# A change to a kernel

A Trainium2 kernel in raw Bass. Each change is traced through the code before it is run; then its result is given, and at the end why.

## The inputs

From the reference program:

~~~python
D_MODEL = 1024
BATCH = 1
SEQ = 256
DEPTH = 2
CHUNK = 64
HEAD_DIM = 64
N_HEADS_ATTN = 8
N_IDX_HEADS = 4
IDX_DIM = 64
TOPK_MAX = 256
Q_BLOCK = 64
N_HEADS_RET = 4
N_HEADS_MLSTM = 4
CONV_WIDTH = 4
ROPE_THETA = 10000.0
N_EXPERTS = 16
N_GROUPS = 4
EXPERTS_PER_GROUP = N_EXPERTS // N_GROUPS
TOP_K_EXPERTS = 2
D_FF_EXPERT = 256
LN_EPS = 1e-5
MIX_ATTN = N_HEADS_ATTN * HEAD_DIM
MIX_RET = N_HEADS_RET * HEAD_DIM
MIX_MLSTM = N_HEADS_MLSTM * HEAD_DIM
D_MIX = MIX_ATTN + MIX_RET + MIX_MLSTM
DEEPNORM_ALPHA = (2.0 * DEPTH) ** 0.25
DEEPNORM_BETA = (8.0 * DEPTH) ** -0.25
SPLIT_SIZES = (
    MIX_ATTN, MIX_ATTN, MIX_ATTN,
    N_IDX_HEADS * IDX_DIM, IDX_DIM, N_IDX_HEADS,
    MIX_RET, MIX_RET, MIX_RET, MIX_RET,
    MIX_MLSTM, MIX_MLSTM, MIX_MLSTM, MIX_MLSTM,
    N_HEADS_MLSTM, N_HEADS_MLSTM,
)
IN_PROJ_WIDTH = sum(SPLIT_SIZES)
SPLIT_OFFSETS = tuple(int(v) for v in np.cumsum((0,) + SPLIT_SIZES)[:-1])
SPLIT_POINTS = SPLIT_OFFSETS[1:]
BLOCK = 128
def setup_inputs(seed=0):
    out = dict(first_inputs(seed))
    for name, value in second_inputs(seed + 1).items():
        if name != "x":
            out[name + "_2"] = value
    return out
def setup_inputs(seed=0):
    import zlib
    import numpy as np
    out = dict(_drawn_inputs(seed))
    spreads = {}
    factors = {'i_bias': 64.0,
     'conv_b': 4.193,
     'lam_k1_2': 5.04,
     'lam_q2_2': 3.417,
     'lam_k2_2': 3.135,
     'gmlp_ln_b_2': 5.255,
     'swa_sinks_2': 4.212,
     'g_ple_gate_2': 4.403}
    for name, (base, spread) in spreads.items():
        noise = np.random.default_rng([zlib.crc32(name.encode()), seed]).standard_normal(out[name].shape)
        drawn = base * np.exp(spread * noise) if base else spread * noise
        out[name] = __import__('jax').numpy.asarray(drawn.astype(out[name].dtype))
    for name, factor in factors.items():
        out[name] = (out[name] * factor).astype(out[name].dtype)
    return out
~~~

## The kernel

This version passes the check below. Parts that the changes do not touch are left out, as marked.

~~~python
from contextlib import ExitStack
import concourse.bass as bass
# ... lines 3 to 8 stand in the diff
AX = mybir.AxisListType
P = 128
D = 1024
SEQ = 256
TT = SEQ // P
KT = D // P
DEPTH = 2
HD = 64
HALF = HD // 2
N = 512
# ... lines 19 to 33 left out
NR = 4
NE = 16
NG = 4
EG = NE // NG
FE = 256
ADA = 6 * D // N
CONV = 4
# ... lines 41 to 46 left out
DFF = 2816
NF = DFF // FE
PLE = 256
# ... lines 50 to 52 left out
GS = 4
GW_MAX = 520
ARENA = 15400
SMALL = 640
DS = 2
ORDER = (
# ... lines 59 to 62 left out
ORDER_D = ([f"dn{e}" for e in range(NE)], [f"dn{e}" for e in range(NF)] + ["up"])
DMAS = ({f"ada{c}": 1 for c in range(ADA)} | {f"gu{e}": 2 for e in range(NE)},
# ... lines 65 to 107 left out
class Done:
    def __init__(self, sem, known):
        self.sem, self.known = sem, known
        self.block, self.l, self.n = None, None, 0
        self.marks, self.per, self.stride, self.first = {}, [0, 0], {}, 0
# ... lines 113 to 116 left out
        self.block, self.l, self.n = block, l, 0
    def end(self):
        self.per[self.block] = self.n
    def loop(self, name, n):
        self.inner, self.inner_n, self.inner_from = name, n, self.n
    def loop_end(self):
        step = self.n - self.inner_from
# ... lines 124 to 126 left out
    def step(self, name=None):
        self.n += 1
        if name is not None:
            self.also(name)
        return 1
    def also(self, name):
        assert (self.block, name) not in self.marks, name
        self.marks[self.block, name] = (self.n, self.inner)
# ... lines 135 to 137 left out
    def before(self, by):
# ... lines 139 to 145 left out
    def at(self, by, name, i=None):
        if not self.known:
            return 1
        n, inner = self.known["marks"][by.block, name]
        if by.block is None:
            return n
        v = by.l * self.known["per"][by.block] + (self.base(by.block) + n)
        return v if inner is None else v + i * self.known["stride"][inner]
    def counted(self):
        return {"marks": self.marks, "per": self.per, "stride": self.stride, "first": self.first}
class Ring:
    def __init__(self, sems, slots, orders, dmas):
        self.sems, self.slot, self.count, self.per = sems, {}, {}, []
        for b, order in enumerate(orders):
            total = [0] * slots
            for c, name in enumerate(order):
                s = c % slots
                total[s] += 16 * dmas[b].get(name, 1)
                self.slot[b, name], self.count[b, name] = s, total[s]
            self.per.append(total)
    def sem(self, by, name):
        return self.sems[self.slot[by.block, name]]
    def level(self, by, name, more=0):
        b, s = by.block, self.slot[by.block, name]
        first = DEPTH * self.per[0][s] if b else 0
        return by.l * self.per[b][s] + (first + self.count[b, name]) + more
def program(nc, ins, out, known):
    ctx = ExitStack()
# ... lines 174 to 187 stand in the diff
        rows = sb("rows", [P, 2, D])
        gb = sb("gb", [P, D])
        ones = sb("ones", [P, N])
        zeros = sb("zeros", [P, P])
        cosf = sb("cosf", [P, TT, HD])
        sinf = sb("sinf", [P, TT, HD])
# ... lines 194 to 213 stand in the diff
                a = a.rearrange("p (a b) -> p a b", a=shape[0])
            elif len(shape) == 3:
                a = a.rearrange("p (a b c) -> p a b c", a=shape[0], b=shape[1])
            return a
        s_used = [0]
        def sc(n):
            a = small[:, s_used[0]:s_used[0] + n]
            s_used[0] += n
            assert s_used[0] <= SMALL
            return a
        psum = ctx.enter_context(nc.psum_tensor("psum", [P, 8, N], F32))
        tensor_done, vector_done, scalar_done = sem("tensor_done"), sem("vector_done"), sem("scalar_done")
        g_landed = [sem(f"g_landed{i}") for i in range(GS)]
        d_landed = [sem(f"d_landed{i}") for i in range(DS)]
        start_loaded, params_loaded, rows_loaded = sem("start_loaded"), sem("params_loaded"), sem("rows_loaded")
        const_loaded, stored, waited = sem("const_loaded"), sem("stored"), sem("waited")
        known = known or {}
        T = Done(tensor_done, known.get("T"))
        V = Done(vector_done, known.get("V"))
        A = Done(scalar_done, known.get("A"))
        S = Done(None, known.get("S"))
        G = Ring(g_landed, GS, ORDER, DMAS)
        DN = Ring(d_landed, DS, ORDER_D, ({}, {}))
        def gslot(block, name):
# ... lines 238 to 243 stand in the diff
        def rows_count(by):
            b = by.block
            return by.l * (16 * ROWS[b]) + (16 * ROWS[b] + (DEPTH * 16 * ROWS[0] if b else 0))
        bank_of, on_bank = {}, {}
        turn = [0]
        def take(name, reader, bank=None, pair=False):
            if bank is None:
                bank = turn[0] + (turn[0] % 2 if pair else 0)
                bank %= 6
                turn[0] = (bank + (2 if pair else 1)) % 6
            banks = (bank, bank + 1) if pair else (bank,)
            for last in dict.fromkeys(on_bank[b] for b in banks if b in on_bank):
                pe.wait_ge(last[0].sem, last[0].at(T, *last[1:]))
                if pair:
                    pe.sem_inc(waited)
            for b in banks:
                on_bank[b] = (reader, ("read", name))
            bank_of[T.block, name] = (bank, pair)
            return psum[:, bank:bank + 2, :] if pair else psum[:, bank, :]
        def bank(E, name):
            b, pair = bank_of[E.block, name]
            return psum[:, b:b + 2, :] if pair else psum[:, b, :]
# ... lines 266 to 276 stand in the diff
        wT = roped.rearrange("p a n -> p (a n)")[:, 768:1536].rearrange("p (a n) -> p a n", a=2)
        hn = rel.rearrange("p a n -> p (a n)")[:, 0:N].rearrange("p (h d) -> p h d", h=8)
        sq = rel.rearrange("p a n -> p (a n)")[:, N:2 * N].rearrange("p (h d) -> p h d", h=8)
        acc = tmp
        grow = ex.rearrange("p a n -> p (a n)").rearrange("p (r n) -> p r n", r=6)
        restart()
        qT2, kT2, at2 = buf(3, SEQ), buf(3, SEQ), buf(2, SEQ)
# ... lines 284 to 297 stand in the diff
        st, agg, rstd = sc(12), sc(2 * TT), sc(2 * TT)
        hs, hv = sc(8), sc(8)
        gcol, den = sc(16), sc(NR)
        ibias, fbias = sc(1), sc(1)
        scores, biased, bmask, onehot, sel, gate = (sc(TT * NE) for _ in range(6))
# ... lines 303 to 310 left out
        block = ctx.enter_context(nc.Block())
# ... lines 312 to 320 left out
        def transposed_x(tag, src, reader):
            for g in range(KT // 2):
                ps = take((tag, g), reader)
# ... lines 324 to 328 left out
        def token_product(ps, t, w, n):
            for k in range(KT):
# ... lines 331 to 363 stand in the diff
                    pe.wait_ge(on_bank[b][0].sem, on_bank[b][0].at(T, *on_bank[b][1:]))
                    pe.sem_inc(waited)
                    del on_bank[b]
# ... lines 367 to 378 stand in the diff
                    e = 1 + j
                    before = (("hid", "loop", j - 1, 1), i) if j else (("hid", "loop", 3, 1), i - 1)
# ... lines 381 to 402 stand in the diff
                ps = take((tag, "S", s), V, pair=True)
                scores_of(ps, s).then_inc(tensor_done, T.step((tag, "S", s)))
            for s in range(min(2, n)):
                score_step(s)
            for s in range(n):
                pe.wait_ge(probs_src(s)[0].sem, probs_src(s)[0].at(T, *probs_src(s)[1:]))
                ps = take((tag, "PT", s), A)
# ... lines 410 to 421 left out
        def pe_first(l):
# ... lines 423 to 425 left out
            pe.wait_ge(vector_done, V.before(T))
            pe.wait_ge(scalar_done, A.before(T))
# ... lines 428 to 460 left out
                last.then_inc(tensor_done, T.step((name, "T", t)))
# ... lines 462 to 553 left out
            def ml_scores(h):
# ... lines 555 to 557 left out
                nc.tensor.matmul(ps[:, 0:SEQ], crows[0:NR, 4 + h, :], grow[0:NR, 3, :], start=True, stop=True).then_inc(tensor_done, T.step(("ml", "M", h)))
                ps = take(("ml", "S", h), V)
                transposed_scores(ps, qkT, h).then_inc(tensor_done, T.step(("ml", "S", h)))
# ... lines 561 to 563 left out
            for h in range(NR):
# ... lines 565 to 570 left out
                nc.tensor.matmul(o1[:, c:c + HD + 1], sT[:, h % 2, SEQ:384], mv[:, 1, h, :], start=False, stop=True).then_inc(tensor_done, T.step(("ml", "PV", h)))
# ... lines 572 to 575 left out
            pe.wait_ge(vector_done, V.at(T, "o_cat"))
            transposed_x("oT", o_cat, A)
            pe.wait_ge(scalar_done, A.at(T, ("oTc", KT // 2 - 1)))
            for h in range(2):
                pe.wait_ge(G.sem(T, f"wo{h}"), G.level(T, f"wo{h}"))
                for t in range(TT):
                    ps = take(("wo", t, h), V)
                    token_product(ps, t, gslot(0, f"wo{h}"), N).then_inc(tensor_done, T.step(("wo", t, h)))
            ada_columns("modf", range(6, 10), 7)
            ada_rows(2, 10)
# ... lines 586 to 599 stand in the diff
        def pe_second(l):
            T.begin(1, l)
            on_bank.clear()
            turn[0] = 0
            pe.wait_ge(vector_done, V.before(T))
            pe.wait_ge(scalar_done, A.before(T))
            pe.wait_ge(params_loaded, params_count(T))
            ps = take("gains", V)
# ... lines 608 to 620 left out
            pe.wait_ge(vector_done, V.at(T, ("hT", KT // 2 - 1)))
            def features(name, blocks):
                pe.wait_ge(G.sem(T, name), G.level(T, name))
# ... lines 624 to 682 left out
            pe_attention("win", WIN, win_scores, lambda s: (sm2[:, s % 2, :], 2 * TT), win_values,
                         lambda s: (A, ("win", "exp", s)), pT2,
                         {0: (("win", "O", 0), V, 6), WG: (("win", "O", 1), V, 7)})
            pe.wait_ge(vector_done, V.at(T, "o_cat"))
            transposed_x("oT", o_cat, A)
            pe.wait_ge(scalar_done, A.at(T, ("oTc", KT // 2 - 1)))
            for h in range(2):
                pe.wait_ge(G.sem(T, f"wo{h}"), G.level(T, f"wo{h}"))
                for t in range(TT):
                    ps = take(("wo", t, h), A)
# ... lines 693 to 703 stand in the diff
                for h in range(2):
                    ps = take(("e", t, h), A)
                    for k in range(PLE // P):
                        last = nc.tensor.matmul(ps, pTT[:, k, t * P:(t + 1) * P], dslot(1, "up")[:, k, h * N:(h + 1) * N],
                                                start=k == 0, stop=k == PLE // P - 1)
                    last.then_inc(tensor_done, T.step(("e", t, h)))
            pe.wait_ge(vector_done, V.at(T, ("xn", "ple")))
            transposed_x("xT3", o_cat, V)
            pe.wait_ge(vector_done, V.at(T, ("hT3", KT // 2 - 1)))
            for h in range(2):
                pe.wait_ge(G.sem(T, f"pg{h}"), G.level(T, f"pg{h}"))
                for t in range(TT):
                    ps = take(("pg", t, h), A)
                    token_product(ps, t, gslot(1, f"pg{h}"), N).then_inc(tensor_done, T.step(("pg", t, h)))
            T.end()
        @block.tensor
        def _(pe):
            pe.wait_ge(start_loaded, 16 * 8)
            nc.tensor.transpose(psum[:, 0, 0:KT], c8, ident[0:KT, 0:KT]).then_inc(tensor_done, T.step("c"))
# ... lines 723 to 730 left out
        def tt(o, a, b, op):
            return nc.vector.tensor_tensor(o, a, b, op)
# ... lines 733 to 782 left out
        def layer_norm(name):
# ... lines 784 to 795 left out
            for t in range(TT):
                ts(x[:, t, :], x[:, t, :], agg[:, 2 * t:2 * t + 1], rstd[:, TT + t:TT + t + 1], ALU.subtract, ALU.mult).then_inc(vector_done, V.step())
# ... lines 798 to 802 left out
        def modulated(tag, name, shift, scale):
            for g in range(KT // 2):
                dve.wait_ge(tensor_done, T.at(V, (tag, g)))
                ps = bank(V, (tag, g))
                for f in range(2):
                    k = 2 * g + f
# ... lines 809 to 835 stand in the diff
            dve.wait_ge(tensor_done, T.before(V))
            for c in range(4):
# ... lines 838 to 852 left out
                    dve.wait_ge(tensor_done, T.at(V, (slots[i - 3][0], "T", slots[i - 3][1])))
# ... lines 854 to 862 left out
            def top_k(t):
# ... lines 864 to 866 left out
                for h in range(NI):
                    prev = cblock[:, C1["vis"] + t * SEQ:C1["vis"] + t * SEQ + nk] if h == 0 else w
# ... lines 869 to 959 left out
            nc.vector.tensor_copy(gcol, ps[:, 0:16]).then_inc(vector_done, V.step(("read", "gcol")))
# ... lines 961 to 998 left out
            tt(hflat, hflat, mo, ALU.mult).then_inc(vector_done, V.step())
            dve.wait_ge(vector_done, V.now())
            head_norm("ml", 8, True)
            nc.vector.tensor_copy(o_cat[:, :, 768:1024], sq.rearrange("p (t h) d -> p t (h d)", t=TT)).then_inc(vector_done, V.step("o_cat"))
# ... lines 1003 to 1025 left out
            nc.vector.tensor_copy(mod[2], ps[:, 0:KT]).then_inc(vector_done, V.step())
            dve.wait_ge(vector_done, V.now())
            ts(mod[3], ps[:, KT:2 * KT], 1.0, None, ALU.add).then_inc(vector_done, V.step(("read", "modf")))
# ... lines 1029 to 1035 stand in the diff
            dve.wait_ge(vector_done, V.now())
            b4, pr = v3(biased, EG), v3(pairs, 6)
            tt(pr[:, :, 0:2], b4[:, :, 0:2], b4[:, :, 2:4], ALU.add).then_inc(vector_done, V.step())
# ... lines 1039 to 1082 left out
                dve.wait_ge(tensor_done, T.at(V, ("dn0", NE - 1) if t == 0 else ("dn1", NE - 1)))
# ... lines 1084 to 1116 left out
        def dve_second(l):
# ... lines 1118 to 1136 left out
            nc.vector.tensor_copy(gcols, ps[:, 0:3 * KT + GG]).then_inc(vector_done, V.step(("read", "gains")))
# ... lines 1138 to 1217 left out
            for s, (t, g) in enumerate(WIN):
# ... lines 1219 to 1223 left out
                for h in range(2):
                    stt(sm2[:, s % 2, h * SEQ:(h + 1) * SEQ], wd, -SWA_SLOPES[h * WG + g] / wscale, ps[:, h, 0:SEQ], ALU.mult, ALU.add).then_inc(vector_done, V.step(("read", ("win", "S", s)) if h else None))
                    dve.wait_ge(vector_done, V.now())
                vmax(nm2, sm2[:, s % 2, :].rearrange("p (h k) -> p h k", h=2)).then_inc(vector_done, V.step())
# ... lines 1228 to 1232 left out
                tt(dsum[:, c:c + WG + 1:WG], sk, msink, ALU.subtract).then_inc(vector_done, V.step())
# ... lines 1234 to 1236 left out
            def win_out(t):
# ... lines 1238 to 1242 left out
                dve.wait_ge(tensor_done, T.at(V, ("win", "PV", (t + 1) * WG - 1)))
                tt(o_cat[:, t, 640:1024].rearrange("p (h d) -> p h d", h=WH), bank(V, ("win", "O", t))[:, 0:WH * HD].rearrange("p (h d) -> p h d", h=WH), over(rinv[:, WH:2 * WH], WH, HD), ALU.mult).then_inc(vector_done, V.step(("read", ("win", "O", t))))
                dve.wait_ge(vector_done, V.now())
# ... lines 1246 to 1254 stand in the diff
            pre_norm("ple")
            gained("xT3", "hT3", 2 * KT)
            for h in range(2):
                for t in range(TT):
                    dve.wait_ge(scalar_done, A.at(V, ("sig", t, h)))
                    o = y2[:, t, h * N:(h + 1) * N]
# ... lines 1261 to 1267 left out
        def _(dve):
# ... lines 1269 to 1272 left out
            nc.vector.memset(cin, 0.0).then_inc(vector_done, V.step())
            dve.wait_ge(vector_done, V.now())
            nc.vector.memset(mv, 1.0).then_inc(vector_done, V.step())
# ... lines 1276 to 1305 left out
            tt(cact[:, :], cact[:, :], psum[:, 0, 0:KT], ALU.mult).then_inc(vector_done, V.step())
# ... lines 1307 to 1316 left out
                dve_second(l)
        def activate(o, a, f, **k):
# ... lines 1319 to 1343 stand in the diff
            act.wait_ge(scalar_done, A.now())
        def act_first(l):
            A.begin(0, l)
            act.wait_ge(vector_done, V.before(A))
            act.wait_ge(tensor_done, T.before(A))
            def rows_T(name, dst, blocks):
                for t in range(TT):
                    act.wait_ge(tensor_done, T.at(A, (name, "T", t)))
                    ps = bank(A, (name, "T", t))
                    copy(dst[:, 0:blocks, t * P:(t + 1) * P], ps[:, 0:blocks * P].rearrange("p (b n) -> p b n", b=blocks)).then_inc(scalar_done, A.step((name, "Tc", t)))
# ... lines 1354 to 1356 left out
            def relu(t):
# ... lines 1358 to 1362 left out
                for h in range(2):
                    activate(rel[:, 2 * h:2 * h + 2, 0:nk], ps[:, h, :].rearrange("p (i k) -> p i k", i=2)[:, :, 0:nk], ACT.Relu).then_inc(scalar_done, A.step(("rel", t) if h else None))
# ... lines 1365 to 1369 left out
            for t in range(TT):
                act.wait_ge(tensor_done, T.at(A, ("av", t)))
                ps = bank(A, ("av", t))
                copy(av[:, t, :], ps).then_inc(scalar_done, A.step(("av", t)))
# ... lines 1374 to 1408 left out
            activate(grow[0:NR, 5, :], grow[0:NR, 4, :], ACT.Exp, scale=-1.0).then_inc(scalar_done, A.step("erow"))
            act.wait_ge(scalar_done, A.now())
            for s, (t, i) in enumerate(ATT):
                nk = (t + 1) * P
                act.wait_ge(vector_done, V.at(A, ("att", "max", s)))
                for h in range(2):
                    o = sm[:, s % 2, h * nk:(h + 1) * nk]
                    c = t * NA + 2 * i + h
                    activate(o, o, ACT.Exp, bias=ngm[:, 2 * (s % 2) + h:2 * (s % 2) + h + 1], accum_out=rsum[:, c:c + 1]).then_inc(scalar_done, A.step(("att", "exp", s) if h else None))
# ... lines 1418 to 1423 left out
                copy(pT[:, s % 2, 0:n], ps[:, 0:n]).then_inc(scalar_done, A.step(("att", "pT", s)))
# ... lines 1425 to 1427 left out
            for h in range(NR):
                act.wait_ge(vector_done, V.at(A, ("ml", "arg", h)))
                activate(wT[:, h % 2, :], wT[:, h % 2, :], ACT.Exp).then_inc(scalar_done, A.step(("ml", "exp", h)))
                act.wait_ge(scalar_done, A.now())
            root_of("ml", hv)
            for g in range(KT // 2):
                act.wait_ge(tensor_done, T.at(A, ("oT", g)))
                ps = bank(A, ("oT", g))
                copy(hT[:, 2 * g:2 * g + 2, :].rearrange("p f n -> p (f n)"), ps).then_inc(scalar_done, A.step(("oTc", g)))
# ... lines 1437 to 1447 stand in the diff
            A.end()
        def sum_squares(name, src):
            for t in range(TT):
                activate(junk, src[:, t, :], ACT.Square, accum_out=agg[:, t:t + 1]).then_inc(scalar_done, A.step((name, "ss") if t else None))
                act.wait_ge(scalar_done, A.now())
            root_of(name, rstd[:, 0:TT])
        def act_second(l):
            A.begin(1, l)
            act.wait_ge(vector_done, V.before(A))
            act.wait_ge(tensor_done, T.before(A))
            act.wait_ge(vector_done, V.at(A, "lsum"))
            activate(lsum, lsum, ACT.Exp).then_inc(scalar_done, A.step("lexp"))
# ... lines 1460 to 1463 left out
            copy(wsT.rearrange("p g n -> p (g n)"), ps).then_inc(scalar_done, A.step("wsT"))
# ... lines 1465 to 1468 left out
            copy(pTT.rearrange("p k n -> p (k n)"), ps).then_inc(scalar_done, A.step("pT"))
            act.wait_ge(scalar_done, A.now())
            A.also(("read", "p"))
            def features(name, dst, blocks):
                for b in range(0, blocks, 2):
# ... lines 1474 to 1476 left out
                    copy(dst[:, b:b + n, :].rearrange("p f n -> p (f n)"), ps[:, 0:n * SEQ]).then_inc(scalar_done, A.step((name, "c", b // 2)))
# ... lines 1478 to 1500 left out
            def diff_exp(s):
                act.wait_ge(vector_done, V.at(A, ("diff", "max", s)))
                for c in range(2):
                    o = sm2[:, s % 2, c * SEQ:(c + 1) * SEQ]
                    k = 2 * (s % 2) + c
                    activate(o, o, ACT.Exp, bias=ngm[:, k:k + 1], scale=DQK ** -0.5, accum_out=rsum[:, k:k + 1]).then_inc(scalar_done, A.step(("diff", "exp", s) if c else None))
# ... lines 1507 to 1512 left out
            for t in range(TT):
                act.wait_ge(vector_done, V.at(A, ("diff", "var", t)))
                activate(hv[:, 0:DH], hv[:, 0:DH], ACT.Sqrt).then_inc(scalar_done, A.step(("diff", "sqrt", t)))
                act.wait_ge(scalar_done, A.now())
            for s, (t, g) in enumerate(WIN):
                act.wait_ge(vector_done, V.at(A, ("win", "max", s)))
                for h in range(2):
                    o = sm2[:, s % 2, h * SEQ:(h + 1) * SEQ]
                    k, c = 2 * (s % 2) + h, t * NA + h * WG + g
                    activate(o, o, ACT.Exp, bias=ngm[:, k:k + 1], scale=HD ** -0.5, accum_out=rsum[:, c:c + 1]).then_inc(scalar_done, A.step(("win", "exp", s) if h else None))
                    act.wait_ge(scalar_done, A.now())
                if g == WG - 1:
                    d = dsum[:, t * WH:(t + 1) * WH]
                    activate(d, d, ACT.Exp).then_inc(scalar_done, A.step(("win", "sink", t)))
                    act.wait_ge(scalar_done, A.now())
                probs_T("win", s, 2 * SEQ)
            for g in range(KT // 2):
                act.wait_ge(tensor_done, T.at(A, ("oT", g)))
                ps = bank(A, ("oT", g))
# ... lines 1532 to 1537 stand in the diff
                    ps = bank(A, ("wo", t, h))
                    copy(y2[:, t, h * N:(h + 1) * N], ps).then_inc(scalar_done, A.step(("read", ("wo", t, h))))
                    act.wait_ge(scalar_done, A.now())
# ... lines 1541 to 1546 stand in the diff
                act.wait_ge(tensor_done, T.at(A, ("dn0", NF - 1) if t == 0 else ("dn1", NF - 1)))
                for h in range(2):
                    copy(y2[:, t, h * N:(h + 1) * N], psum[:, 4 + 2 * t + h, :]).then_inc(scalar_done, A.step(("read", ("acc", 2 * t + h))))
                    act.wait_ge(scalar_done, A.now())
            sum_squares(("post", "ffn"), y2)
            for t in range(TT):
                for h in range(2):
                    act.wait_ge(tensor_done, T.at(A, ("e", t, h)))
                    ps = bank(A, ("e", t, h))
                    copy((e2 if t == 0 else e2b)[:, h * N:(h + 1) * N], ps).then_inc(scalar_done, A.step(("read", ("e", t, h))))
# ... lines 1557 to 1559 left out
            for h in range(2):
                for t in range(TT):
                    act.wait_ge(tensor_done, T.at(A, ("pg", t, h)))
                    ps = bank(A, ("pg", t, h))
                    activate(y2[:, t, h * N:(h + 1) * N], ps, ACT.Sigmoid).then_inc(scalar_done, A.step(("sig", t, h)))
# ... lines 1565 to 1570 left out
        def _(a):
            act.wait_ge(tensor_done, T.at(A, "c"))
            activate(cact[:, :], psum[:, 0, 0:KT], ACT.Sigmoid).then_inc(scalar_done, A.step("sigc"))
# ... lines 1574 to 1586 left out
        def experts_load(ne, gu_src, dn_src, freed_g, freed_d):
            n = NIT[ne]
            b = S.block
            def one(e, number, wait_g, wait_d):
                if wait_g is not None:
                    sp.wait_ge(wait_g[0].sem, wait_g[0].at(S, *wait_g[1:]))
                gate_w, up_w = gu_src(number)
                g = gslot(b, f"gu{e}")
                s = g_landed[G.slot[b, f"gu{e}"]]
                load(g[:, :, 0:FE], gate_w, s)
                load(g[:, :, FE:2 * FE], up_w, s)
                if wait_d is not None:
                    sp.wait_ge(wait_d[0].sem, wait_d[0].at(S, *wait_d[1:]))
                load(dslot(b, f"dn{e}"), dn_src(number), d_landed[DN.slot[b, f"dn{e}"]])
# ... lines 1601 to 1734 left out
            sp.wait_ge(tensor_done, T.at(S, ("dn1", NF - 2)))
# ... lines 1736 to 1744 left out
        def _(sp):
# ... lines 1746 to 1769 left out
def kernel(**inputs):
# ... lines 1771 to 1780 left out
    _, known = build(None)
    nc, _ = build(known)
    r = _run(nc, [arrays], core_ids=[0])
    return r.results[0]["out_x"].reshape(1, SEQ, D)
~~~

## The check

Each version is built for the chip and then run in the instruction-level simulator with its race detector on. The run must end, and the outputs must be finite and agree with the reference within bounds. A version can fail by a data race, a semaphore race, a deadlock, NaN or inf, wrong values, a read of memory that it has not written, or a refusal by the build. The simulator fills memory that was never written with NaN and refuses most reads of bytes that still belong to an earlier tile.

## Change 1, to the kernel above

~~~diff
--- before.py
+++ after.py
@@ -3,6 +3,7 @@
 from concourse import mybir
 import numpy as np
 F32 = mybir.dt.float32
+F32R = mybir.dt.float32r
 I32 = mybir.dt.int32
 ALU = mybir.AluOpType
 ACT = mybir.ActivationFunctionType
@@ -174,14 +175,18 @@
     with ctx:
         def sb(name, shape, dt=F32):
             return ctx.enter_context(nc.sbuf_tensor(name, shape, dt))
+        def sb_parts(name, shape):
+            with nc.sbuf_tensor(name, shape, F32) as whole:
+                pass
+            return whole, ctx.enter_context(nc.sbuf_tensor(f"{name}_parts", shape, F32R))
         def sem(name):
             return ctx.enter_context(nc.semaphore(name))
         pe, dve, act, sp = nc.tensor, nc.vector, nc.scalar, nc.sync
-        gring = sb("gring", [P, GS, KT, GW_MAX])
-        dring = sb("dring", [P, DS, FE // P, D])
+        gring, gring_rest = sb_parts("gring", [P, GS, KT, GW_MAX])
+        dring, dring_rest = sb_parts("dring", [P, DS, FE // P, D])
         x = sb("x", [P, TT, D])
-        hT = sb("hT", [P, KT, SEQ])
-        o_cat = sb("o_cat", [P, TT, D])
+        hT, hT_parts = sb_parts("hT", [P, KT, SEQ])
+        o_cat, o_cat_parts = sb_parts("o_cat", [P, TT, D])
         cshared = sb("cshared", [P, C_SHARED])
         cblock = sb("cblock", [P, C1_W])
         crows = sb("crows", [ADA, 8, P])
@@ -194,20 +199,20 @@
         cact = sb("cact", [P, KT])
         wr = sb("wr", [P, KT, NE])
         br = sb("br", [P, NE])
-        ex = sb("ex", [P, 3, TT * FE])
+        ex, ex_parts = sb_parts("ex", [P, 3, TT * FE])
         sact = ex[:, 0, :].rearrange("p (t f) -> p t f", t=TT)
         hid = ex[:, 1, :].rearrange("p (t f) -> p t f", t=TT)
-        hidT = ex[:, 2, :].rearrange("p (t f n) -> p t f n", t=TT, f=FE // P)
+        hidT = ex_parts[:, 2, :].rearrange("p (t f n) -> p t f n", t=TT, f=FE // P)
         small = sb("small", [P, SMALL])
         tmp = sb("tmp", [P, 2, N])
-        arena = sb("arena", [P, ARENA])
+        arena, arena_parts = sb_parts("arena", [P, ARENA])
         ident = cshared[:, 0:P]
         used = [0]
         def restart():
             used[0] = 0
-        def buf(*shape):
+        def buf(*shape, of=arena):
             size = int(np.prod(shape))
-            a = arena[:, used[0]:used[0] + size]
+            a = of[:, used[0]:used[0] + size]
             used[0] += size
             assert used[0] <= ARENA, used[0]
             if len(shape) == 2:
@@ -238,6 +243,10 @@
             return gring[:, G.slot[block, name]]
         def dslot(block, name):
             return dring[:, DN.slot[block, name]]
+        def g_rest(block, name):
+            return gring_rest[:, G.slot[block, name]]
+        def d_rest(block, name):
+            return dring_rest[:, DN.slot[block, name]]
         def params_count(by):
             b = by.block
             return by.l * (16 * PARAMS[b]) + (16 * PARAMS[b] + (DEPTH * 16 * PARAMS[0] if b else 0))
@@ -266,11 +275,12 @@
         roped = buf(3, N)
         idxT, aqT, akT, rrT = buf(3, SEQ), buf(4, SEQ), buf(4, SEQ), buf(4, SEQ)
         av, rv, rg = buf(TT, N), buf(TT, 256), buf(TT, 256)
-        cin, qkT = buf(4, SEQ + CONV - 1), buf(4, SEQ)
-        mv, mo = buf(TT, NR, HD + 1), buf(TT, 256)
+        qkT, mo = buf(4, SEQ), buf(TT, 256)
         rel, bias = buf(NI, SEQ), buf(TT, SEQ)
         score = buf(SEQ)
         sm, pT = buf(2, N), buf(2, N)
+        tail = used[0]
+        cin, mv = buf(4, SEQ + CONV - 1), buf(TT, NR, HD + 1)
         brow = buf(N)
         convw = buf(4, CONV + 1)
         sT = roped.rearrange("p a n -> p (a n)")[:, 0:768].rearrange("p (a n) -> p a n", a=2)
@@ -284,14 +294,25 @@
         cT2 = buf(4, SEQ)
         avcv, buv, vn, wsT = buf(TT, N), buf(TT, N), buf(TT, GW), buf(GG, P)
         wsp = buf(GG, P)
-        sm2, pT2 = buf(2, N), buf(2, N)
+        pT2 = buf(2, N)
         hn2, sq2 = buf(DH, HD), buf(DH, HD)
-        prow, pTT = buf(TT, PLE), buf(PLE // P, SEQ)
+        sm2 = buf(2, N)
+        prow = buf(TT, PLE)
         grows, glnrow, subrow = buf(P), buf(2, GW), buf(HD)
         lamrow = buf(4, DQK)
         e2, e2b = gb[:, :], buf(D)
-        y2 = arena[:, 0:TT * D].rearrange("p (t n) -> p t n", t=TT)
         junk = sm2.rearrange("p a n -> p (a n)")
+        restart()
+        w_hi = [buf(KT, N, of=arena_parts) for _ in range(2)]
+        d_hi = [buf(FE // P, D, of=arena_parts) for _ in range(2)]
+        hidT_lo = buf(TT, FE // P, P, of=arena_parts)
+        assert used[0] <= tail, (used[0], tail)
+        used[0] = tail
+        y2, pTT = buf(TT, D), buf(PLE // P, SEQ)
+        used[0] = tail
+        h_hi = (o_cat_parts[:, :, :].rearrange("p t n -> p (t n)").rearrange("p (k n) -> p k n", k=KT),
+                buf(KT, SEQ, of=arena_parts))
+        h_lo = hT_parts
         mod = [sc(KT) for _ in range(4)]
         iw, ngm, rsum = sc(TT * NI), sc(2 * 2), sc(TT * NA)
         rinv, top8 = sc(TT * NA), sc(8)
@@ -331,33 +352,38 @@
                 last = nc.tensor.matmul(ps[:, 0:n], hT[:, k, t * P:(t + 1) * P], w[:, k, 0:n],
                                         start=k == 0, stop=k == KT - 1)
             return last
+        def split_product(ps, hi, lo, w, w_rest, start, stop):
+            nc.tensor.matmul(ps, hi, w, start=start, stop=False)
+            nc.tensor.matmul(ps, hi, w_rest, start=False, stop=False)
+            return nc.tensor.matmul(ps, lo, w, start=False, stop=stop)
         def feature_product(ps, w, c0, m, at):
             for k in range(KT):
                 last = nc.tensor.matmul(ps[0:m, at:at + SEQ], w[:, k, c0:c0 + m], hT[:, k, :],
                                         start=k == 0, stop=k == KT - 1)
             return last
-        def pe_experts(ne, start, block_no):
+        def pe_experts(ne, start, block_no, routed=None):
             n = NIT[ne]
-            def gu(e, t, i, name, read):
-                if t == 0:
-                    pe.wait_ge(G.sem(T, f"gu{e}"), G.level(T, f"gu{e}", 0 if i is None else i * 32))
-                if read is not None:
-                    pe.wait_ge(vector_done, V.at(T, *read))
-                token_product(psum[:, t, :], t, gslot(block_no, f"gu{e}"), N).then_inc(tensor_done, T.step(name))
+            def gu(e, t, i, name, before):
+                if before is not None:
+                    pe.wait_ge(vector_done, V.at(T, *before))
+                w, w_rest = w_hi[e % 2], g_rest(block_no, f"gu{e}")
+                for k in range(KT):
+                    last = split_product(psum[:, t, :], h_hi[block_no][:, k, t * P:(t + 1) * P], h_lo[:, k, t * P:(t + 1) * P],
+                                         w[:, k, :], w_rest[:, k, 0:N], k == 0, k == KT - 1)
+                last.then_inc(tensor_done, T.step(name))
             def tr(t, i, name, hid_name):
                 pe.wait_ge(vector_done, V.at(T, hid_name, i))
                 for f in range(FE // P):
                     last = nc.tensor.transpose(psum[:, 2 + t, f * P:(f + 1) * P], hid[:, t, f * P:(f + 1) * P], ident)
                 last.then_inc(tensor_done, T.step(name))
-            def dn(e, t, i, name, copied, more, first=False, final=False):
-                pe.wait_ge(scalar_done, A.at(T, *copied))
-                if t == 0:
-                    pe.wait_ge(DN.sem(T, f"dn{e}"), DN.level(T, f"dn{e}", more))
-                w = dslot(block_no, f"dn{e}")
+            def dn(e, t, i, name, copied, first=False, final=False):
+                pe.wait_ge(vector_done, V.at(T, *copied))
+                w, w_rest = d_hi[e % 2], d_rest(block_no, f"dn{e}")
                 for f in range(FE // P):
                     for h in range(2):
-                        last = nc.tensor.matmul(psum[:, 4 + 2 * t + h, :], hidT[:, t, f, :], w[:, f, h * N:(h + 1) * N],
-                                                start=first and f == 0, stop=final and f == FE // P - 1)
+                        last = split_product(psum[:, 4 + 2 * t + h, :], hidT[:, t, f, :], hidT_lo[:, t, f, :],
+                                             w[:, f, h * N:(h + 1) * N], w_rest[:, f, h * N:(h + 1) * N],
+                                             first and f == 0, final and f == FE // P - 1)
                 last.then_inc(tensor_done, T.step(name))
             for b in range(8):
                 if b in on_bank:
@@ -367,12 +393,14 @@
             pe.wait_ge(start[0].sem, start[0].at(T, *start[1:]))
             for h in range(2):
                 nc.tensor.matmul(psum[:, 6 + h, :], zeros[0:1, :], ones[0:1, :], start=True, stop=False)
-            gu(0, 0, None, ("gu0", 0), None)
+            gu(0, 0, None, ("gu0", 0), (("parts", 0), None))
+            if routed is not None:
+                routed()
             gu(0, 1, None, ("gu1", 0), None)
             tr(0, None, ("tr", 0, 0), ("hid", 0, 0))
-            gu(1, 0, None, ("gu0", 1), (("hid", 0, 0), None))
+            gu(1, 0, None, ("gu0", 1), (("parts", 1), None))
             tr(1, None, ("tr", 0, 1), ("hid", 0, 1))
-            dn(0, 0, None, ("dn0", 0), (("hidT", 0, 0), None), 0, first=True)
+            dn(0, 0, None, ("dn0", 0), (("hidT", 0, 0), None), first=True)
             with nc.tensor.Fori(0, n) as i:
                 T.loop(f"pe{block_no}", n)
                 for j in range(4):
@@ -381,22 +409,22 @@
                     gu(e, 1, i, ("gu1", "loop", j), before)
                     tr(0, i, ("tr", "loop", j, 0), ("hid", "loop", j, 0))
                     copied = (("hidT", "loop", j - 1, 1), i) if j else (("hidT", "loop", 3, 1), i - 1)
-                    dn(e - 1, 1, i, ("dn1", "loop", j), copied, i * 32)
-                    gu(e + 1, 0, i, ("gu0", "loop", j), (("hid", "loop", j, 0), i))
+                    dn(e - 1, 1, i, ("dn1", "loop", j), copied)
+                    gu(e + 1, 0, i, ("gu0", "loop", j), (("parts", "loop", j), i))
                     tr(1, i, ("tr", "loop", j, 1), ("hid", "loop", j, 1))
-                    dn(e, 0, i, ("dn0", "loop", j), (("hidT", "loop", j, 0), i), i * 32)
+                    dn(e, 0, i, ("dn0", "loop", j), (("hidT", "loop", j, 0), i))
                 T.loop_end()
             for e in range(1 + 4 * n, ne):
                 prev = ("loop", 3) if e == 1 + 4 * n else (e - 1,)
                 it = n - 1 if e == 1 + 4 * n else None
                 gu(e, 1, None, ("gu1", e), (("hid", *prev, 1), it))
                 tr(0, None, ("tr", e, 0), ("hid", e, 0))
-                dn(e - 1, 1, None, ("dn1", e - 1), (("hidT", *prev, 1), it), 0)
+                dn(e - 1, 1, None, ("dn1", e - 1), (("hidT", *prev, 1), it))
                 if e + 1 < ne:
-                    gu(e + 1, 0, None, ("gu0", e + 1), (("hid", e, 0), None))
+                    gu(e + 1, 0, None, ("gu0", e + 1), (("parts", e + 1), None))
                 tr(1, None, ("tr", e, 1), ("hid", e, 1))
-                dn(e, 0, None, ("dn0", e), (("hidT", e, 0), None), 0, final=e == ne - 1)
-            dn(ne - 1, 1, None, ("dn1", ne - 1), (("hidT", ne - 1, 1), None), 0, final=True)
+                dn(e, 0, None, ("dn0", e), (("hidT", e, 0), None), final=e == ne - 1)
+            dn(ne - 1, 1, None, ("dn1", ne - 1), (("hidT", ne - 1, 1), None), final=True)
         def pe_attention(tag, steps, scores_of, widths, values_of, probs_src, probs_T, outs):
             n = len(steps)
             def score_step(s):
@@ -586,14 +614,15 @@
             ada_rows(3, 11)
             pe.wait_ge(vector_done, V.at(T, "ln1"))
             transposed_x("xT2", x, V)
-            pe.wait_ge(vector_done, V.at(T, ("hT2", KT // 2 - 1)))
-            ps = take("router", A)
-            for t in range(TT):
-                for k in range(KT):
-                    last = nc.tensor.matmul(ps[:, t * NE:(t + 1) * NE], hT[:, k, t * P:(t + 1) * P], wr[:, k, :],
-                                            start=k == 0, stop=k == KT - 1)
-            last.then_inc(tensor_done, T.step("router"))
-            pe_experts(NE, (V, ("hT2", KT // 2 - 1)), 0)
+            def router():
+                ps = psum[:, 3, :]
+                for t in range(TT):
+                    for k in range(KT):
+                        for n, part in enumerate((h_hi[0].bitcast(F32), h_lo[:, :, :].bitcast(F32))):
+                            last = nc.tensor.matmul(ps[:, t * NE:(t + 1) * NE], part[:, k, t * P:(t + 1) * P], wr[:, k, :],
+                                                    start=k == 0 and n == 0, stop=k == KT - 1 and n == 1)
+                last.then_inc(tensor_done, T.step("router"))
+            pe_experts(NE, (V, ("hT2", "parts")), 0, router)
             T.end()
         DIFF = [(t, h) for t in range(TT) for h in range(DH)]
         WIN = [(t, g) for t in range(TT) for g in range(WG)]
@@ -693,11 +722,11 @@
                     token_product(ps, t, gslot(1, f"wo{h}"), N).then_inc(tensor_done, T.step(("wo", t, h)))
             pe.wait_ge(vector_done, V.at(T, ("xn", "ffn")))
             transposed_x("xT2", o_cat, V)
-            pe_experts(NF, (V, ("hT2", KT // 2 - 1)), 1)
+            pe_experts(NF, (V, ("hT2", "parts")), 1)
             for b in range(4):
                 on_bank[4 + b] = (A, ("read", ("acc", b)))
             for t in range(TT):
-                on_bank[t], on_bank[2 + t] = (V, ("hid", NF - 1, t)), (A, ("hidT", NF - 1, t))
+                on_bank[t], on_bank[2 + t] = (V, ("hid", NF - 1, t)), (V, ("hidT", NF - 1, t))
             pe.wait_ge(DN.sem(T, "up"), DN.level(T, "up"))
             pe.wait_ge(scalar_done, A.at(T, "pT"))
             for t in range(TT):
@@ -809,27 +838,47 @@
                     ts(hT[:, k, :], ps[:, f * SEQ:(f + 1) * SEQ], scale[:, k:k + 1], shift[:, k:k + 1], ALU.mult, ALU.add).then_inc(vector_done, V.step(("read", (tag, g)) if f else None))
                     dve.wait_ge(vector_done, V.now())
                 V.also((name, g))
+        def input_rest(name):
+            for g in range(KT // 2):
+                dve.wait_ge(scalar_done, A.at(V, (name, "hi", g)))
+                tt(h_lo[:, 2 * g:2 * g + 2, :], hT[:, 2 * g:2 * g + 2, :], h_hi[V.block][:, 2 * g:2 * g + 2, :], ALU.subtract).then_inc(vector_done, V.step((name, "parts") if g == KT // 2 - 1 else None))
+        def weights_rest(e, i, rounded, name):
+            w, w_rest, hi = gslot(V.block, f"gu{e}"), g_rest(V.block, f"gu{e}"), w_hi[e % 2]
+            for q in range(2):
+                k = slice(q * KT // 2, (q + 1) * KT // 2)
+                dve.wait_ge(scalar_done, A.at(V, (*rounded, q), i))
+                tt(w_rest[:, k, 0:N], w[:, k, 0:N], hi[:, k, :], ALU.subtract).then_inc(vector_done, V.step(name if q else None))
         def dve_experts(ne, gated):
             n = NIT[ne]
-            def one(e, silu, i, name, column):
+            def one(e, i, step, name, column, following):
                 for t in range(TT):
-                    dve.wait_ge(scalar_done, A.at(V, (*silu, t), i))
+                    dve.wait_ge(scalar_done, A.at(V, ("silu", *step, t), i))
                     up = psum[:, t, FE:2 * FE]
                     if gated:
                         stt(hid[:, t, :], up, column(t), sact[:, t, :], ALU.mult, ALU.mult).then_inc(vector_done, V.step((*name, t)))
                     else:
                         tt(hid[:, t, :], up, sact[:, t, :], ALU.mult).then_inc(vector_done, V.step((*name, t)))
+                    if t == 0:
+                        if following is not None:
+                            weights_rest(e + 1, i, ("w_hi", *following), ("parts", *following))
+                        dve.wait_ge(scalar_done, A.at(V, ("d_hi", *step), i))
+                        d = dslot(V.block, f"dn{e}")
+                        tt(d_rest(V.block, f"dn{e}"), d, d_hi[e % 2], ALU.subtract).then_inc(vector_done, V.step())
+                for t in range(TT):
+                    dve.wait_ge(scalar_done, A.at(V, ("hidT", *step, t), i))
+                    tt(hidT_lo[:, t, :, :].rearrange("p f n -> p (f n)"), psum[:, 2 + t, 0:FE],
+                       hidT[:, t, :, :].rearrange("p f n -> p (f n)"), ALU.subtract).then_inc(vector_done, V.step(("hidT", *step, t)))
             def static_column(e):
                 return lambda t: gate[:, t * NE + e:t * NE + e + 1]
-            one(0, ("silu", 0), None, ("hid", 0), static_column(0))
+            one(0, None, (0,), ("hid", 0), static_column(0), (1,))
             with nc.vector.Fori(0, n) as i:
                 V.loop(f"dve{V.block}", n)
                 for j in range(4):
-                    one(None, ("silu", "loop", j), i, ("hid", "loop", j),
-                        lambda t, j=j: gate[:, bass.ds(i * 4 + (t * NE + 1 + j), 1)])
+                    one(1 + j, i, ("loop", j), ("hid", "loop", j),
+                        lambda t, j=j: gate[:, bass.ds(i * 4 + (t * NE + 1 + j), 1)], ("loop", j))
                 V.loop_end()
             for e in range(1 + 4 * n, ne):
-                one(e, ("silu", e), None, ("hid", e), static_column(e))
+                one(e, None, (e,), ("hid", e), static_column(e), (e + 1,) if e + 1 < ne else None)
         def dve_first(l):
             V.begin(0, l)
             dve.wait_ge(scalar_done, A.before(V))
@@ -1029,7 +1078,9 @@
             dve.wait_ge(vector_done, V.now())
             gate_row(10, 0)
             gate_row(11, 1)
+            weights_rest(0, None, ("w_hi", 0), ("parts", 0))
             modulated("xT2", "hT2", mod[2], mod[3])
+            input_rest("hT2")
             dve.wait_ge(scalar_done, A.at(V, "router"))
             v3 = lambda a, n: a.rearrange("p (t n) -> p t n", n=n)
             tt(v3(biased, NE), v3(scores, NE), br[:, :].unsqueeze(1).to_broadcast([P, TT, NE]), ALU.add).then_inc(vector_done, V.step())
@@ -1246,9 +1297,11 @@
             win_out(0)
             win_out(1)
             V.also("o_cat")
+            weights_rest(0, None, ("w_hi", 0), ("parts", 0))
             post_norm("mix", 0)
             pre_norm("ffn")
             gained("xT2", "hT2", KT)
+            input_rest("hT2")
             dve_experts(NF, False)
             dve.wait_ge(vector_done, V.now())
             post_norm("ffn", 1)
@@ -1319,25 +1372,40 @@
             return nc.scalar.activation(o, a, f, **k)
         def copy(o, a):
             return nc.scalar.activation(o, a, ACT.Copy)
+        def rounded_weights(e, i, more, name):
+            act.wait_ge(G.sem(A, f"gu{e}"), G.level(A, f"gu{e}", more))
+            w = gslot(A.block, f"gu{e}")
+            for q in range(2):
+                k = slice(q * KT // 2, (q + 1) * KT // 2)
+                copy(w_hi[e % 2][:, k, :], w[:, k, 0:N]).then_inc(scalar_done, A.step(("w_hi", *name, q)))
+        def rounded_input(name):
+            for g in range(KT // 2):
+                act.wait_ge(vector_done, V.at(A, (name, g)))
+                copy(h_hi[A.block][:, 2 * g:2 * g + 2, :], hT[:, 2 * g:2 * g + 2, :]).then_inc(scalar_done, A.step((name, "hi", g)))
         def act_experts(ne):
             n = NIT[ne]
-            def one(gu0, gu1, trs, i0, i, silu, copied):
-                for t, (gu, it) in enumerate(((gu0, i0), (gu1, i))):
-                    act.wait_ge(tensor_done, T.at(A, gu, it))
-                    activate(sact[:, t, :], psum[:, t, 0:FE], ACT.Silu).then_inc(scalar_done, A.step((*silu, t)))
+            def one(e, i, i0, more, gu0, gu1, step, following):
+                act.wait_ge(tensor_done, T.at(A, gu0, i0))
+                activate(sact[:, 0, :], psum[:, 0, 0:FE], ACT.Silu).then_inc(scalar_done, A.step(("silu", *step, 0)))
+                if following is not None:
+                    rounded_weights(e + 1, i, more, following)
+                act.wait_ge(DN.sem(A, f"dn{e}"), DN.level(A, f"dn{e}", more))
+                copy(d_hi[e % 2], dslot(A.block, f"dn{e}")).then_inc(scalar_done, A.step(("d_hi", *step)))
+                act.wait_ge(tensor_done, T.at(A, gu1, i))
+                activate(sact[:, 1, :], psum[:, 1, 0:FE], ACT.Silu).then_inc(scalar_done, A.step(("silu", *step, 1)))
                 for t in range(TT):
-                    act.wait_ge(tensor_done, T.at(A, (*trs, t), i))
-                    copy(hidT[:, t, :, :].rearrange("p f n -> p (f n)"), psum[:, 2 + t, 0:FE]).then_inc(scalar_done, A.step((*copied, t)))
-            one(("gu0", 0), ("gu1", 0), ("tr", 0), None, None, ("silu", 0), ("hidT", 0))
+                    act.wait_ge(tensor_done, T.at(A, ("tr", *step, t), i))
+                    copy(hidT[:, t, :, :].rearrange("p f n -> p (f n)"), psum[:, 2 + t, 0:FE]).then_inc(scalar_done, A.step(("hidT", *step, t)))
+            one(0, None, None, 0, ("gu0", 0), ("gu1", 0), (0,), (1,))
             with nc.scalar.Fori(0, n) as i:
                 A.loop(f"act{A.block}", n)
                 for j in range(4):
-                    first = (("gu0", "loop", j - 1), i) if j else (("gu0", "loop", 3), i - 1)
-                    one(first[0], ("gu1", "loop", j), ("tr", "loop", j), first[1], i, ("silu", "loop", j), ("hidT", "loop", j))
+                    gu0, i0 = (("gu0", "loop", j - 1), i) if j else (("gu0", "loop", 3), i - 1)
+                    one(1 + j, i, i0, i * 32, gu0, ("gu1", "loop", j), ("loop", j), ("loop", j))
                 A.loop_end()
             for e in range(1 + 4 * n, ne):
-                first = (("gu0", "loop", 3), n - 1) if e == 1 + 4 * n else (("gu0", e), None)
-                one(first[0], ("gu1", e), ("tr", e), first[1], None, ("silu", e), ("hidT", e))
+                gu0, i0 = (("gu0", "loop", 3), n - 1) if e == 1 + 4 * n else (("gu0", e), None)
+                one(e, None, i0, 0, gu0, ("gu1", e), (e,), (e + 1,) if e + 1 < ne else None)
         def root_of(name, var, o=None):
             act.wait_ge(vector_done, V.at(A, (name, "var")))
             activate(var, var, ACT.Sqrt).then_inc(scalar_done, A.step((name, "sqrt")))
@@ -1437,11 +1505,12 @@
                 act.wait_ge(scalar_done, A.now())
                 A.also(("read", ("oT", g)))
             root_of("ln1", rstd[:, 0:TT])
+            rounded_weights(0, None, 0, (0,))
+            rounded_input("hT2")
             act.wait_ge(tensor_done, T.at(A, "router"))
-            ps = bank(A, "router")
+            ps = psum[:, 3, :]
             activate(scores, ps[:, 0:TT * NE], ACT.Sigmoid).then_inc(scalar_done, A.step("router"))
             act.wait_ge(scalar_done, A.now())
-            A.also(("read", "router"))
             act_experts(NE)
             act.wait_ge(scalar_done, A.now())
             root_of("ln2", rstd[:, 0:TT])
@@ -1532,6 +1601,7 @@
                 copy(hT[:, 2 * g:2 * g + 2, :].rearrange("p f n -> p (f n)"), ps).then_inc(scalar_done, A.step(("oTc", g)))
                 act.wait_ge(scalar_done, A.now())
                 A.also(("read", ("oT", g)))
+            rounded_weights(0, None, 0, (0,))
             for h in range(2):
                 for t in range(TT):
                     act.wait_ge(tensor_done, T.at(A, ("wo", t, h)))
@@ -1541,6 +1611,7 @@
             sum_squares(("post", "mix"), y2)
             act.wait_ge(vector_done, V.at(A, ("x", "mix")))
             sum_squares(("pre", "ffn"), x)
+            rounded_input("hT2")
             act_experts(NF)
             act.wait_ge(scalar_done, A.now())
             for t in range(TT):
~~~

### Trace

1. Hunks in order.
- `F32R` is added.
- `sb_parts` allocates an F32 tensor, frees it, and allocates an F32R tensor of the same shape.
- gring, dring, hT, o_cat, ex and arena go through it. `hidT` moves to `ex_parts`, and `buf` gains `of=`.
- `g_rest` and `d_rest` give F32R views of the ring slots.
- Arena: cin and mv move behind `tail`, and sm2 moves. New are w_hi, d_hi, hidT_lo and h_hi. y2, pTT and h_hi[1] start at `tail`.
- PE: `split_product` is added. gu and dn drop their G/DN waits and wait on V "parts" and V "hidT". The router moves to bank 3, after gu0(0).
- DVE: `input_rest`, `weights_rest`, the d_rest subtract and the hidT_lo subtract.
- ACT: `rounded_weights`, `rounded_input`, the d_hi copy, and the router read from bank 3.

2. Aliasing. `h_lo = hT - h_hi` is written through hT_parts while hT is read. `w_rest = w - hi` is written over its slot. No total grows if the freed bytes are handed out again, and the change relies on that. Without it gring alone would be 4·8·520·4 = 66,560 B twice. Whether the simulator accepts a read under the freed name is behaviour that is not printed.

3. Arena fit. w_hi is 2·4096, d_hi 2·2048 and hidT_lo 512, which totals 12,800 floats.
- Block-0 buffers before `tail`: roped 1536, idxT/aqT/akT/rrT 3840, av/rv/rg 2048, qkT/mo 1536, rel/bias 1536 (NI = 4), score 256, sm/pT 2048. These sum to 12,800, so the assert holds with equality.
- From `tail`, y2 2048 plus pTT 512 ends at 15,360 ≤ 15,400.

4. h_hi[1] shares [12800, 14848) with y2. ACT writes h_hi in `rounded_input` after `act.wait_ge(vector_done, V.at(A, ("x", "mix")))`, so post_norm("mix") has finished reading y2. ACT's own reads in `sum_squares` are self-waited. y2 is written again after T ("dn0", NF-1), which follows every gu in PE order. pTT lies at 14848 and above, outside both.

5. Block-1 `junk` (sm2) against w_hi[0] = [0, 4096), which is written before the `sum_squares` calls. Before sm2 stand 768+768+512+1024 = 3072 and avcv/buv 2048, so sm2 starts past 5120. Junk falls in w_hi[1] or later, which is first written after silu(0,0). The post-ffn junk write follows the T waits ("dn1", NF-1). e2b is written after the last dn. The early w_hi[0] write follows ACT's wait on T ("oT", 3), which follows V "o_cat", so attention's use of qT2, kT2, at2 and cT2 is over.

6. Block 0, first writes.
- `rounded_weights(0)` follows `root_of("ln1")`, which waits on V, after attention.
- h_hi[0] overwrites o_cat after V ("hT2", g). That follows T ("xT2", g), later than the oT transposes that read o_cat.
- `acc = tmp` is untouched.

7. Router. PE waits V ("hT2", "parts") before gu0(0), so both parts exist. Bank 3 was cleared by the `on_bank` loop. The next write to bank 3 is tr(0,1), which waits V ("hid", 0, 1). That step follows `dve.wait_ge(scalar_done, A.at(V, "router"))`, so the sigmoid has read the bank. Each t group opens with `start` only at k=0, n=0 and finishes before the next. Values are hi + lo = hT exactly.

8. Deadlock, expert 0. ACT runs silu(0,0), w_hi(1), d_hi(0), silu(0,1), hidT copies. DVE runs hid(0,0), parts(1), d_rest(0), hid(0,1), hidT_lo. PE runs gu0(0), router, gu1(0), tr(0,0), gu0(1), tr(0,1), dn0(0). gu0(1) needs parts(1), which needs w_hi(1), which needs only silu(0,0) and the gu1 DMA. No PE wait points at something that needs a later PE step.
- Can the loads block? ACT waits gu(e+1) and dn(e) after gu0(e). dn(e) shares its slot (DS = 2) with dn(e-2), and dn1(e-2) is issued before gu0(e). gu(e+1) shares with gu(e-3).
- SP's freed waits are left out (1601 to 1734), as is NIT.

9. Loop levels. With e = 1+j, ACT waits gu(e+1) at `more = i*32`. One slot recurs once per trip with 2 DMAs, giving 32. The dn slot recurs twice per trip with 16 each, also 32. At i=0, j=0, `i0 = -1` on ("gu0","loop",3) points one stride back at gu0(1). The last three steps before the loop are still gu0(1), tr(0,1) and dn0(0), in the same order as the body's last three. The same holds for V ("hid","loop",3,1) and ("hidT","loop",3,1) at i-1: `one(0, …, (1,))` emits the same eight steps (hid, two rest halves, d_rest, hid, two hidT_lo make seven) as each loop body. The count is seven in both, so the offset lands on expert 0. Parity e%2 is fixed by j.

10. Removed wait: gu0(e+1) no longer waits ("hid", e, 0). "parts"(e+1) is a later DVE step than hid(e,0), so the count covers the bank-0 read, and silu(e,0) through DVE's wait. gu1(e) needs parts(e), which gu0(e) already waited for.

11. w_hi reuse. ACT writes w_hi[(e+1)%2] after T gu0(e). The last PE reader was gu1(e-1), earlier in matmul order. The DVE reader parts(e-1) was waited by gu0(e-1).

12. d_hi reuse. ACT writes d_hi[e%2] after gu0(e). dn1(e-2) precedes gu0(e) on PE, in the prologue (none), the loop and the tail. The DVE reader d_rest(e-2) precedes V hidT(e-2,·), which dn(e-2) waited for. dn0(e) waits V ("hidT", e, 0), later than d_rest(e).

13. hidT and hidT_lo, slot t.
- ACT writes hidT[0] after tr(e,0), which follows dn0(e-1).
- hidT[1] is written after tr(e,1), which follows dn1(e-1).
- DVE writes hidT_lo[t] after A hidT(e,t), so it inherits both orders.
- ACT's overwrite also follows DVE's earlier read, since dn(e-1,t) waited for it.

14. Banks 2 and 3 now have two readers. The Trainium skill, "PSUM — Partial Sum Buffer", states that ScalarE and VectorE reads of one bank collide. DVE reads after `A.at(V, ("hidT", *step, t), i)`, so they are serial. tr(e+1,0) waits hid(e+1,0), later on DVE than hidT_lo(e,·). `on_bank[2+t]` is moved to V accordingly.

15. In-place subtracts against DMA. DVE reads slot data after ACT's copy, which waited for the landing. The refill must follow the PE reads of w_rest (through gu1) and d_rest (through dn1). The printed `sp.wait_ge(tensor_done, T.at(S, ("dn1", NF - 2)))` guards "up" at that level. DVE's write precedes those matmuls by step 10 and step 12.

16. Legality and values. DMAs land in F32 names, so no cast arises on the SP queue. Every F32R matmul operand is written by ACT or DVE under an F32R name, and both operands are F32R. Each DVE op has at most one PSUM input. Mixed F32/F32R inputs to `tt` are not addressed: the Trainium skill does not say. The dropped lo·rest term is the product of two rounding residuals and is small. In block 1 bank accumulation flags keep `first and f == 0` on the first matmul only.

17. Weighing. No printed access lacks an ordering, and no wait cycle appears. The open points are unprinted: aliasing of the freed names and F32R handling in the builder. The riskiest new access is ACT's write of `d_hi[e % 2]`, closed by `act.wait_ge(tensor_done, T.at(A, gu0, i0))`, with dn1(e-2) ahead of gu0(e). The forecast is a pass.

Verdict before the run: it passes the check (chance of passing: 62 in 100).

### Result

The version passed the check.

## Why change 1 passed

A near version read memory that it had not written, or went out of bounds:

~~~text
RuntimeError: Attempt to read data for sbuf tensor o_cat (id: 13) accessed memory that's potentially conflicting with
  - o_cat_parts (line 181, 
~~~

From that version to this one:

~~~diff
--- before.py
+++ after.py
@@ -617,8 +617,7 @@
             def router():
                 ps = psum[:, 3, :]
-                h_hi0 = o_cat[:, :, :].rearrange("p t n -> p (t n)").rearrange("p (k n) -> p k n", k=KT)
                 for t in range(TT):
                     for k in range(KT):
-                        for n, part in enumerate((h_hi0, hT)):
+                        for n, part in enumerate((h_hi[0].bitcast(F32), h_lo[:, :, :].bitcast(F32))):
                             last = nc.tensor.matmul(ps[:, t * NE:(t + 1) * NE], part[:, k, t * P:(t + 1) * P], wr[:, k, :],
                                                     start=k == 0 and n == 0, stop=k == KT - 1 and n == 1)
~~~

The weakest place was the pair of names that `sb_parts` lays over the same bytes. The rule comes from the message and the check's description, not from a skill page: the simulator refuses most reads under one tensor's name of bytes that now belong to the other.

In block 0, `rounded_input` writes `h_hi[A.block]`, a view of `o_cat_parts`. `input_rest` writes `h_lo`, which is `hT_parts`. The router reads both afterwards. The line that keeps it right is `enumerate((h_hi[0].bitcast(F32), h_lo[:, :, :].bitcast(F32)))`: it changes the dtype to match `wr` but stays on the tensors that were written.

The near version read `h_hi0 = o_cat[:, :, :]...` instead, and its message names that pair: a read of `o_cat` conflicting with `o_cat_parts`. Its second operand, `hT`, would likely have been refused the same way against `hT_parts` (not run).

Reads of `o_cat` also stand in the passing kernel, such as `transposed_x("oT", o_cat, A)`. That read follows `V.at(T, "o_cat")`, after DVE has written under that name. Ring slots are likewise read as `gslot` or `dslot` after a DMA under that name, and as `g_rest` or `d_rest` after DVE's subtract.

The near version addresses the same bytes behind the same wait, so its refusal is likely a matter of the checker alone. The pass settles nothing about float32r on the chip (not run).

The trace in hindsight. The forecast was right, but the deciding risk was left open. Step 2 set aliased names aside as unprinted, step 7 ordered the router without checking under which name it reads, and step 17 ranked `d_hi[e % 2]` as riskiest. Steps 10 to 14 and 16 carried the pass.

False: step 9, "the same eight steps"; the count is seven, as its next sentence says. Step 1 is also false in that `pTT` does not start at `tail`: it follows `y2`, at 14848, as step 4 has it.

Step 7's "hi + lo = hT exactly" is stated without a derivation. Steps 3 (NI), 5, 8, 9 and 15 rested partly on left-out lines.

The result settles that the build accepts the aliasing and mixed F32/F32R `tt` inputs, and that the simulator found no race in SP's refills. The trace named no second fault.

To carry over. When a change lays two tensor names over the same SBUF bytes, check for each read which name last wrote those bytes. For the rule on names, a read in another dtype is safe in the simulator as a `bitcast` of the written tensor; through the other name most such reads are refused.
